# Sum-of-squares gathering for the first two RMS norms, reworked from whole tokens to half-token partial sums

A Trainium2 kernel in Tile, reviewed for correctness before it was run.

## The reference

~~~python
import jax, jax.numpy as jnp
from jax import lax
import numpy as np
D_MODEL = 1024
BATCH = 1
SEQ = 512
DEPTH = 1
MEM_LEN = 256
CONV_W = D_MODEL
CONV_K = 3
SB_HEADS = 8
SB_HEAD_DIM = 128
SB_W = SB_HEADS * SB_HEAD_DIM
Q_BLOCK = 128
X_HEADS = 4
X_HEAD_DIM = D_MODEL // X_HEADS
D_FF = 2816
RMS_EPS = 1e-6
PROJ_SIZES = (CONV_W, CONV_W, CONV_W, SB_W, SB_W, SB_W, D_MODEL, D_MODEL)
kernel_name = 'hybrid_conv_stickbreak_macaron_layer'
def rms_norm(x, g):
    xf = x.astype(jnp.float32)
    y = xf * lax.rsqrt(jnp.mean(xf * xf, axis=-1, keepdims=True) + RMS_EPS)
    return (y * g.astype(jnp.float32)).astype(x.dtype)
def swiglu(x, w_gu, w_down):
    gate, up = jnp.split(x @ w_gu, 2, axis=-1)
    return (jax.nn.silu(gate) * up) @ w_down
def short_conv(x, w):
    c = x.shape[-1]
    return lax.conv_general_dilated(
        x, w[:, None, :].astype(x.dtype), window_strides=(1,), padding=[(CONV_K - 1, 0)],
        dimension_numbers=('NWC', 'WIO', 'NWC'), feature_group_count=c)
def stick_breaking_attention(q, k, v):
    seq = q.shape[2]
    scale = SB_HEAD_DIM ** -0.5
    outs = []
    for blk in range(seq // Q_BLOCK):
        start = blk * Q_BLOCK
        end = start + Q_BLOCK
        z = jnp.einsum('bhqd,bhkd->bhqk', q[:, :, start:end], k[:, :, :end]).astype(jnp.float32) * scale
        t_pos = start + jnp.arange(Q_BLOCK)[:, None]
        s_pos = jnp.arange(end)[None, :]
        causal = s_pos < t_pos
        log_1m_beta = jnp.where(causal, jax.nn.log_sigmoid(-z), 0.0)
        after = lax.cumsum(log_1m_beta, axis=3, reverse=True) - log_1m_beta
        a = jnp.where(causal, jnp.exp(jax.nn.log_sigmoid(z) + after), 0.0)
        outs.append(jnp.einsum('bhqk,bhkd->bhqd', a, v[:, :, :end].astype(jnp.float32)))
    return jnp.concatenate(outs, axis=2).astype(q.dtype)
def memory_cross_attention(hn, mn, w_cq, w_ckv, w_co):
    b, s, _ = hn.shape
    m = mn.shape[1]
    q = (hn @ w_cq).reshape(b, s, X_HEADS, X_HEAD_DIM)
    k, v = jnp.split(mn @ w_ckv, 2, axis=-1)
    k = k.reshape(b, m, X_HEADS, X_HEAD_DIM)
    v = v.reshape(b, m, X_HEADS, X_HEAD_DIM)
    scores = jnp.einsum('bshd,bmhd->bhsm', q, k).astype(jnp.float32) * (X_HEAD_DIM ** -0.5)
    p = jax.nn.softmax(scores, axis=-1)
    o = jnp.einsum('bhsm,bmhd->bshd', p, v.astype(jnp.float32)).astype(hn.dtype)
    return o.reshape(b, s, D_MODEL) @ w_co
def hybrid_mixer(u, w_in, b_gate, conv_w, w_conv_out, w_attn_out, w_o):
    b, s, _ = u.shape
    split_at = np.cumsum(PROJ_SIZES)[:6].tolist()
    cb, cc, cx, q, k, v, gates = jnp.split(u @ w_in, split_at, axis=-1)
    gate_pre = gates + b_gate
    g_conv, g_sb = jnp.split(jax.nn.sigmoid(gate_pre), 2, axis=-1)
    y_conv = cb * short_conv(cc * cx, conv_w)
    to_heads = lambda t: t.reshape(b, s, SB_HEADS, SB_HEAD_DIM).transpose(0, 2, 1, 3)
    y_sb = stick_breaking_attention(to_heads(q), to_heads(k), to_heads(v))
    y_sb = y_sb.transpose(0, 2, 1, 3).reshape(b, s, SB_W)
    merged = g_conv * (y_conv @ w_conv_out) + g_sb * (y_sb @ w_attn_out)
    return merged @ w_o
def setup_inputs(seed: int = 0) -> dict:
    key = jax.random.key(seed)
    ks = jax.random.split(key, 21)
    f32 = jnp.float32
    def dense(k, shape):
        return jax.random.normal(k, shape, f32) * (shape[0] ** -0.5)
    def gain(k):
        return 1.0 + 0.01 * jax.random.normal(k, (D_MODEL,), f32)
    return {
        'x': jax.random.normal(ks[0], (BATCH, SEQ, D_MODEL), f32),
        'mem': jax.random.normal(ks[1], (BATCH, MEM_LEN, D_MODEL), f32),
        'g_ffn1': gain(ks[2]),
        'w_ffn1_gu': dense(ks[3], (D_MODEL, 2 * D_FF)),
        'w_ffn1_down': dense(ks[4], (D_FF, D_MODEL)),
        'g_mix': gain(ks[5]),
        'w_in': dense(ks[6], (D_MODEL, sum(PROJ_SIZES))),
        'b_gate': 0.01 * jax.random.normal(ks[7], (2 * D_MODEL,), f32),
        'conv_w': jax.random.normal(ks[8], (CONV_K, CONV_W), f32) * (CONV_K ** -0.5),
        'w_conv_out': dense(ks[9], (CONV_W, D_MODEL)),
        'w_attn_out': dense(ks[10], (SB_W, D_MODEL)),
        'w_o': dense(ks[11], (D_MODEL, D_MODEL)),
        'g_cross': gain(ks[12]),
        'g_mem': gain(ks[13]),
        'w_cq': dense(ks[14], (D_MODEL, D_MODEL)),
        'w_ckv': dense(ks[15], (D_MODEL, 2 * D_MODEL)),
        'w_co': dense(ks[16], (D_MODEL, D_MODEL)),
        'g_ffn2': gain(ks[17]),
        'w_ffn2_gu': dense(ks[18], (D_MODEL, 2 * D_FF)),
        'w_ffn2_down': dense(ks[19], (D_FF, D_MODEL)),
        'g_final': gain(ks[20]),
    }
def reference(x, mem, g_ffn1, w_ffn1_gu, w_ffn1_down, g_mix, w_in, b_gate, conv_w,
              w_conv_out, w_attn_out, w_o, g_cross, g_mem, w_cq, w_ckv, w_co,
              g_ffn2, w_ffn2_gu, w_ffn2_down, g_final):
    h = x
    for _ in range(DEPTH):
        h = h + 0.5 * swiglu(rms_norm(h, g_ffn1), w_ffn1_gu, w_ffn1_down)
        h = h + hybrid_mixer(rms_norm(h, g_mix), w_in, b_gate, conv_w, w_conv_out, w_attn_out, w_o)
        h = h + memory_cross_attention(rms_norm(h, g_cross), rms_norm(mem, g_mem), w_cq, w_ckv, w_co)
        h = h + 0.5 * swiglu(rms_norm(h, g_ffn2), w_ffn2_gu, w_ffn2_down)
    return rms_norm(h, g_final)
_drawn_inputs = setup_inputs
def setup_inputs(seed=0):
    import zlib
    import numpy as np
    out = dict(_drawn_inputs(seed))
    spreads = {}
    factors = {'g_ffn1': 8.0,
     'g_mix': 6.147,
     'b_gate': 33.378,
     'g_cross': 64.0,
     'g_mem': 64.0,
     'g_ffn2': 64.0,
     'g_final': 34.837}
    for name, (base, spread) in spreads.items():
        noise = np.random.default_rng([zlib.crc32(name.encode()), seed]).standard_normal(out[name].shape)
        drawn = base * np.exp(spread * noise) if base else spread * noise
        out[name] = __import__('jax').numpy.asarray(drawn.astype(out[name].dtype))
    for name, factor in factors.items():
        out[name] = (out[name] * factor).astype(out[name].dtype)
    return out
~~~

## The kernel before

This version gave wrong values:

~~~text
output 0 (1, 512, 1024): relative error 1.562e-01 (under 2e-2 is asked for); farthest at (0, 366, 822): 75.03260040283203 for -11.557685852050781
~~~

Parts that the change does not touch are left out, as marked.

~~~python
from contextlib import ExitStack, contextmanager
import concourse.bass as bass
import concourse.tile as tile
from concourse import mybir
from concourse._compat import with_exitstack
from concourse.masks import make_identity
F32 = mybir.dt.float32
F32R = mybir.dt.float32r
I32 = mybir.dt.int32
AF = mybir.ActivationFunctionType
ALU = mybir.AluOpType
AX = mybir.AxisListType
P = 128
S = 512
D = 1024
KC = D // P
M = 256
FF = 2816
FC = FF // P
HEADS = 8
XH = 4
EPS = 1e-6
G_FFN1, G_MIX, G_CROSS, G_MEM, G_FFN2 = (8 * i for i in range(5))
B_GC, B_GS = 40, 48
CW = 56
NCONST = 80
BLOCKS = tuple((n, min(512, FF - n)) for n in range(0, FF, 512))
# ... lines 28 to 33 left out
PAIRS = _pairs()
UP = (1, 2, 5, 3, 6, 7, 4)
DOWN = (1, 5, 6, 3, 7, 2, 4)
BANK = {1: "A", 2: "B", 3: "C", 4: "A", 5: "C", 6: "A", 7: "A"}
OPENS = (1, 2, 5)
SIDE = (1, 2, 4, 7, 6, 5, 3)
WIDE = 1408
AHEAD = 2
UNITS_AHEAD, LOADS_AHEAD = 4, 5
@with_exitstack
def layer_kernel(ctx, tc, xt, xr, memt, consts, g_final, w_gu1, w_dn1, w_dt1, w_qk, w_v, w_cx, w_cb, w_gate,
                 w_mix, w_o, w_ck, w_cv, w_cq, w_co, w_gu2, w_dn2, w_dt2, out):
    nc = tc.nc
    cpool = ctx.enter_context(tc.tile_pool(name="cpool", bufs=1))
    spool = ctx.enter_context(tc.tile_pool(name="spool", bufs=4))
    psum = ctx.enter_context(tc.tile_pool(name="psum", bufs=8, space=bass.MemoryType.PSUM))
    dram = ctx.enter_context(tc.tile_pool(name="dram", bufs=1, space=bass.MemoryType.DRAM))
    kept = ctx.enter_context(tc.tile_pool(name="kept", bufs=1))
    KEPT = dict(x1=((P, 1024), 4), whi=((P, 1024), 3), wlo=((P, 1024), 3), E=((P, 4, S), 2), A=((P, S), 8),
                first=((P, 1024), 2))
    pools = {}
    def kept_tile(tag, dt=F32):
        shape, n = KEPT[tag]
        return kept.tile(list(shape), dt, tag=tag, name=nm(tag), bufs=n)
    @contextmanager
    def phase(**bufs):
        with ExitStack() as s:
            for name, n in bufs.items():
                pools[name] = s.enter_context(tc.tile_pool(name=nm(name), bufs=n, reuse_waits="tile"))
            yield
    names = {}
    def nm(base):
        names[base] = names.get(base, 0) + 1
        return f"{base}{names[base]}"
    def act_tile(dt=F32):
        return pools["a"].tile([P, S], dt, tag="a", name=nm("a"))
    def front():
        out = [(kept_tile("A", F32R), kept_tile("A", F32R)) for _ in range(4)]
        for _ in range(2):
            t = kept_tile("E", F32R)
            out += [(t[:, 0, :], t[:, 1, :]), (t[:, 2, :], t[:, 3, :])]
        return out
    def wide_tile(dt=F32):
        return pools["a"].tile([P, WIDE], dt, tag="Z", name=nm("w"), bufs=3)
    def bank(shape=(P, S)):
        return psum.tile(list(shape), F32, tag="ps", name=nm("ps"))
    def zbank():
        return psum.tile([P, S], F32, tag="ps", name=nm("z"))
    cst = cpool.tile([P, NCONST], F32, name="cst")
    def col(base, i):
        return cst[:, base + i:base + i + 1]
    ident = cpool.tile([P, P], F32, name="ident")
    ones = cpool.tile([P, P], F32, name="ones")
    nc.gpsimd.memset(ones, 1.0)
    scratch = spool.tile([P, 1], F32, tag="scratch", name="scratch", bufs=1)
# ... lines 89 to 95 left out
    def split_hi(hi, src, scale=None):
        if scale is None:
            nc.scalar.activation(hi, src, AF.Copy)
        else:
            nc.scalar.activation(hi, src, AF.Copy, scale=scale)
    def split_lo(lo, src, hi, scale=None):
        if scale is None:
            nc.vector.tensor_tensor(out=lo, in0=src, in1=hi.bitcast(F32), op=ALU.subtract)
        else:
# ... lines 105 to 130 left out
    def run():
        order = [n for n, s in enumerate(prog) if s[1] is not None]
        blocks = []
        for n in order:
            if not any(b is prog[n][1] for b in blocks):
                blocks.append(prog[n][1])
        raws, parts = [], {}
        def load():
            block = blocks[len(raws)]
            raws.append([])
            for half in range(2):
                raw = kept_tile("x1")
                nc.sync.dma_start(out=raw, in_=block[:, half * 1024:(half + 1) * 1024])
                raws[-1].append(raw)
        def prepare(n):
            _, block, half, width = prog[n]
            at = next(i for i, b in enumerate(blocks) if b is block)
            while len(raws) < min(at + 2, len(blocks)):
                load()
            hi, lo = kept_tile("whi", F32R), kept_tile("wlo", F32R)
            src = raws[at][half]
            split_hi(hi, src)
# ... lines 153 to 155 left out
        for n, (fn, block, _, _) in enumerate(prog):
            want = 0 if n == 0 else used + 1 if block is None else used + 1 + AHEAD
            while ready < min(want, len(order)):
                prepare(order[ready])
                ready += 1
            if block is None:
                fn()
            else:
# ... lines 164 to 179 left out
    def tile_step(block, half, xs, evac, n=S, k0=0, ktot=KC, box=None):
        box = {} if box is None else box
        def fn(hi, lo):
            nk = hi.shape[1]
# ... lines 184 to 208 left out
    class Norm:
        def __init__(self, n=S, room=act_tile):
            self.n, self.acc, self.room = n, None, room
        def square(self, h):
            sq = self.room()[:, :self.n]
            nc.scalar.activation(sq, h, AF.Square)
            return sq
        def add(self, h):
            sq = self.square(h)
            if self.acc is None:
                self.acc = sq
            else:
                nc.vector.tensor_tensor(out=self.acc, in0=self.acc, in1=sq, op=ALU.add)
        def reduce(self, last=None):
            nt = self.n // P
            ps = zbank()
            parts = [self.acc] if last is None else [self.acc, last]
            for part in parts:
                for t in range(nt):
                    nc.tensor.matmul(ps[:, t:t + 1], part[:, t * P:(t + 1) * P], ones[:, 0:1],
                                     start=part is self.acc and t == 0, stop=part is parts[-1],
                                     skip_group_check=True)
            self.newton(ps[:, :nt])
        def newton(self, sums):
            nt = self.n // P
            v = spool.tile([P, nt], F32, tag="nv", name=nm("nv"))
            nc.vector.tensor_scalar(out=v, in0=sums, scalar1=1.0 / D, scalar2=EPS, op0=ALU.mult, op1=ALU.add)
            yi = spool.tile([P, nt], I32, tag="nyi", name=nm("nyi"))
            nc.vector.tensor_scalar(out=yi, in0=v.bitcast(I32), scalar1=1, scalar2=None,
                                    op0=ALU.logical_shift_right)
            y0 = spool.tile([P, nt], I32, tag="ny0", name=nm("ny0"))
            nc.vector.tensor_scalar(out=y0, in0=yi, scalar1=-1.0, scalar2=float(0x5F3759DF),
                                    op0=ALU.mult, op1=ALU.add)
            y = y0.bitcast(F32)
            for _ in range(3):
                a = spool.tile([P, nt], F32, tag="na", name=nm("na"))
                nc.vector.scalar_tensor_tensor(out=a, in0=y, scalar=-0.5, in1=y, op0=ALU.mult, op1=ALU.mult)
                b = spool.tile([P, nt], F32, tag="nb", name=nm("nb"))
                nc.vector.tensor_tensor(out=b, in0=a, in1=v, op=ALU.mult)
                y2 = spool.tile([P, nt], F32, tag="ny", name=nm("ny"), bufs=8)
                nc.vector.scalar_tensor_tensor(out=y2, in0=b, scalar=1.5, in1=y, op0=ALU.add, op1=ALU.mult)
                y = y2
            self.cols = y
# ... lines 252 to 259 left out
        def spread(self, copy=None):
# ... lines 261 to 263 left out
            self.row = act_tile()[:, :self.n]
            if copy is None:
                nc.vector.tensor_copy(out=self.row, in_=ps)
            else:
# ... lines 268 to 275 left out
    class Plan:
# ... lines 277 to 290 left out
        def run(self):
            made = 0
            place = {id(u): n for n, u in enumerate(self.units)}
            for fn, last in self.steps:
                if last is not None:
                    while made < min(place[id(last)] + 1 + UNITS_AHEAD, len(self.units)):
                        x = self.units[made]
# ... lines 298 to 301 left out
    class Weights:
        STARTS = {"x1": 0, "x2": 3, "x3": 2}
# ... lines 304 to 312 left out
        EARLY = {1: ("x1", 1), 2: ("x2", None), 5: ("x1", "x3", "x1"), 3: ("x3", 1), 6: ("x1", "x1", "x2"),
                 7: ("x3", None), 4: ("x2", None)}
        LATE = {**EARLY, 2: ("x2", "x2", "x1"), 6: ("x1", None), 4: ("x1", None)}
        DMA_ONLY = {**EARLY, 5: ("x1", 2), 6: ("x1", 3), 4: ("x1", None)}
# ... lines 317 to 319 left out
        def make(self, i, u):
# ... lines 321 to 327 left out
            if len(then) == 2:
                src, dst = (self.t[k, u] for k in then)
                nc.vector.tensor_tensor(out=dst, in0=dst, in1=src, op=ALU.add)
            elif then[0] is not None:
                nc.gpsimd.dma_start(out=x, in_=self.src[u][then[0]], accum_op=ALU.add)
            return [(hi[:, j:j + self.n], lo[:, j:j + self.n]) for j in range(0, m, self.n)]
    def mm_strassen(ps, sides, units, first, last, **kw):
# ... lines 335 to 341 left out
    def weight_tile(tag, dt=F32):
        if tag in KEPT:
            return kept_tile(tag, dt)
        return pools["w"].tile([P, 1024], dt, tag=tag, name=nm(tag), bufs=xbufs[tag])
    def side_tile(dt=F32R):
        return pools["s"].tile([P, 1024], dt, tag="side", name=nm("s"))
    def up(g, r, w_gu, begin, source, norm):
        plan, parts = Plan(), {}
        spilled = dram.tile([P, 7, len(PAIRS), 256], F32, name=nm("spilled"))
        negr = spool.tile([P, 4], F32, tag="negr", name=nm("negr"))
# ... lines 352 to 354 left out
        def operands():
            x = box["x"] = [kept_tile("E") for _ in range(2)]
            box["a11"], box["a21"], box["a12"], box["a22"] = (x[k][:, :, s:s + 256] for k in range(2) for s in (0, 256))
            return x
# ... lines 359 to 362 left out
        def make_side(i):
            a11, a21, a12, a22 = (box[k] for k in ("a11", "a21", "a12", "a22"))
            hi, lo = (kept_tile("first", F32R), kept_tile("first", F32R)) if i == 1 else (side_tile(), side_tile())
            parts[i] = hi, lo
            if i in (1, 2):
# ... lines 368 to 377 left out
            if i == 5:
                box["v"] = half(weight_tile("wlob"))
                sum_(box["v"], a22, a21, ALU.subtract)
                sum_(a21, a11, a21, ALU.subtract)
                sum_(a11, box["v"], a11, ALU.add)
                sum_(a12, a11, a12, ALU.subtract)
            src = {5: box.get("v"), 3: a12, 6: a11, 7: a21, 4: a22}[i]
            sign = -1.0 if i == 6 else None
            split_hi(half(hi), src, sign)
# ... lines 387 to 390 left out
        def evac_of(n):
            a = {}
            def copy(key, ps, scale, func=AF.Copy):
                a[key] = kept_tile("A")[:, :n]
                nc.scalar.activation(a[key], ps, func, scale=scale)
            def fused(out, ps, scale):
                nc.vector.scalar_tensor_tensor(out=out, in0=ps, scalar=scale, in1=out, op0=ALU.mult, op1=ALU.add)
            def evac(i, t, ps):
                t2 = t + 2
# ... lines 400 to 403 left out
                    fused(a["g", t], ps, plus[t])
                    nc.scalar.activation(a["g", t], a["g", t], AF.Silu)
                elif i == 5:
                    copy(("u", t2), ps, minus[t2])
                elif i == 3:
                    copy(("u", t), ps, minus[t])
                elif i == 6:
                    fused(a["u", t], ps, minus[t])
                    mul(a["g", t], a["g", t], a.pop(("u", t)))
                elif i == 7:
                    fused(a["u", t2], ps, minus[t2])
                elif i == 4:
                    copy(("g", t2), ps, plus[t2], AF.Silu)
                    mul(a["g", t2], a["g", t2], a.pop(("u", t2)))
            return a, evac
        def turn(a, j, m, place):
            e = kept_tile("E").rearrange("p k (a c) -> p (k a) c", c=256)
            for c, (chunk, order) in enumerate(((j, (2, 3, 0, 1)), (j + m, (0, 1, 2, 3)))):
                ps = bank()
                for n, t in enumerate(order):
                    nc.tensor.transpose(out=ps[:, n * P:(n + 1) * P], in_=a["g", t][:, chunk * P:(chunk + 1) * P],
                                        identity=ident)
                nc.scalar.activation(e[:, 2 * c:2 * c + 2, :].rearrange("p k c -> p (k c)"), ps, AF.Copy)
            nc.vector.tensor_tensor(out=e[:, 4:7:2, :], in0=e[:, 1:4:2, :],
                                    in1=e[:, 0:1, :].to_broadcast([P, 2, 256]), op=ALU.subtract)
            nc.vector.tensor_tensor(out=e[:, 5, :], in0=e[:, 6, :], in1=e[:, 1, :], op=ALU.add)
            nc.vector.tensor_tensor(out=e[:, 7, :], in0=e[:, 5, :], in1=e[:, 2, :], op=ALU.subtract)
            nc.gpsimd.dma_start(out=spilled[:, :, place, :], in_=e[:, 1:, :])
        place, late, row = 0, None, 0
        for b, (_, n) in enumerate(BLOCKS):
            per = 1024 // n
            units = 4 // per
            w = Weights(plan, [[w_gu[row + q * units + u] for q in range(4)] for u in range(units)], n,
                        Weights.EARLY if b else Weights.DMA_ONLY,
                        dict(x1="x2" if b == 1 else "x1", x2="x2" if b > 1 else "x1", x3="x3"))
            row += 4 * units
            for x in w.STARTS:
                for u in range(units):
                    w.load(x, u)
            a, evac = evac_of(n)
            turns = dict(zip((1, 2), late)) if late is not None else {}
            if b == 0:
                plan.step(lambda: begin(plan, operands()))
            banks = {}
            def product(i, us, t, banks, n, evac):
                opens, name = i in OPENS, (BANK[i], t)
                if opens:
                    banks[name] = bank((P, n))
                ps = banks[name]
                sides = [tuple(x[:, k * 256 + t * P:k * 256 + (t + 1) * P] for x in parts[i]) for k in range(4)]
                mm_strassen(ps, sides, us, opens, True, skip_group_check=not opens)
                evac(i, t, ps)
            for p, i in enumerate(UP):
                if p in turns:
                    plan.step(turns[p])
                if b == 0:
                    plan.unit(lambda i=i: make_side(i), -1)
                us = [w.unit(i, u) for u in range(units)]
                for t in range(2):
                    plan.steps.append((lambda i=i, us=us, t=t, banks=banks, n=n, evac=evac:
                                       product(i, us, t, banks, n, evac), us[-1]))
            m = n // P // 2
            late = [lambda a=a, j=j, m=m, p=place + j: turn(a, j, m, p) for j in range(m)]
            place += m
        for job in late:
            plan.step(job)
        plan.run()
        return spilled
    def down(spilled, res, w_dn, w_dt, before, done, between={}):
        plan, n = Plan(), len(PAIRS)
        tiles = [[w_dn[q * (n // 2) + u] for q in range(4)] for u in range(n // 2)] + [[w_dt[q] for q in range(4)]]
        w = Weights(plan, tiles, 512, Weights.LATE, dict(x1="x3", x2="x2", x3="x1"))
        banks = {}
        def side(i, a, m):
            box = {}
            def load():
                box["raw"] = side_tile(F32)[:, :m * 256]
                nc.sync.dma_start(out=box["raw"], in_=spilled[:, SIDE.index(i), a:a + m, :].rearrange("p n c -> p (n c)"))
            def make():
                sign = -1.0 if i == 6 else None
                hi, lo = (side_tile(F32R)[:, :m * 256] for _ in range(2))
                split_hi(hi, box["raw"], sign)
                split_lo(lo, box["raw"], hi, sign)
                return hi, lo
            return plan.unit(make, plan.load(load))
        def evac(i, t, ps):
            t2 = t + 2
            tok, half, f = {1: (t, 0, 0.5), 2: (t, 0, 0.5), 5: (t2, 1, -0.5), 3: (t, 1, -0.5), 6: (t, 1, -0.5),
                            7: (t2, 1, -0.5), 4: (t2, 0, 0.5)}[i]
            o = res(tok, half)
            nc.vector.scalar_tensor_tensor(out=o, in0=ps.rearrange("p (m c) -> p m c", c=P), scalar=f, in1=o,
                                           op0=ALU.mult, op1=ALU.add)
            done(i, t)
        def product(i, sd, us, a, m, t):
            opens, name = i in OPENS, (BANK[i], t)
            if opens and a == 0:
                banks[name] = bank()
            ps = banks[name]
            sides = [tuple(x[:, k * 256 + t * P:k * 256 + (t + 1) * P] for x in sd.parts) for k in range(m)]
            mm_strassen(ps, sides, us, opens and a == 0, a + m == n, skip_group_check=not opens)
            if a + m == n:
                evac(i, t, ps)
        cuts = list(range(0, n, 4))
        order = [(i, a) for i in DOWN[:2] for a in cuts[:-1]] + [(i, cuts[-1]) for i in DOWN[:2]]
        order += [(i, a) for i in DOWN[2:] for a in cuts]
        for place, (i, a) in enumerate(order):
            if place == 0:
                plan.step(before)
            m = min(a + 4, n) - a
            sd = side(i, a, m)
            us = []
            for u in range(a // 2, (a + m + 1) // 2):
                for x, first in (("x1", 1), ("x3", 5), ("x2", 2)):
                    if i == first:
                        w.load(x, u)
                us.append(w.unit(i, u))
            for t in range(2):
                plan.steps.append((lambda i=i, sd=sd, us=us, a=a, m=m, t=t: product(i, sd, us, a, m, t), us[-1]))
            if (i, a) in between:
                plan.step(between[i, a])
        plan.run()
    h_all = cpool.tile([P, KC, S // P, P], F32, name="h")
    h = [h_all[:, k].rearrange("p t c -> p (t c)") for k in range(KC)]
    def residual(tok, half):
        return h_all[:, 4 * half:4 * half + 4, tok, :]
    def token(tok):
        return h_all[:, :, tok, :]
    r1, rm = Norm(), Norm()
    xm, room = [None] * KC, []
    def load_x(plan, x):
        order = []
        def start(fn):
            if order:
                with tc.issue_after(order[-1].ins):
                    order.append(fn())
            else:
                order.append(fn())
        def quarter(k, s_):
            start(lambda: nc.sync.dma_start(out=x[k][:, :, s_:s_ + 256],
                                            in_=xt[4 * k:4 * k + 4, :, s_:s_ + 256].rearrange("k p s -> p k s")))
        nc.gpsimd.dma_start(out=cst, in_=consts)
        quarter(0, 0)
        plan.start_loads(2)
        quarter(1, 0)
        plan.start_loads(4)
        quarter(0, 256)
        quarter(1, 256)
        plan.start_loads(6)
        nc.sync.dma_start(out=h_all, in_=xr)
    def squares_of(tok, sums):
        sq = side_tile(F32)
        nc.scalar.activation(sq.rearrange("p (k c) -> p k c", c=P), token(tok), AF.Square, accum_out=sums[:, tok:tok + 1])
    def norm1():
        sums = spool.tile([P, 4], F32, tag="sums1", name="sums0", bufs=2)
        for tok in range(4):
            squares_of(tok, sums)
        r1.newton(sums)
    turned = {}
    def turn_tokens(ms, ts):
        for m in ms:
            if m not in turned:
                turned[m] = bank()
        for t in ts:
            for m in ms:
                nc.tensor.transpose(out=turned[m][:, t * P:(t + 1) * P], in_=h_all[:, m, t, :], identity=ident)
    def split_turned(ms):
        for m in ms:
            ps = turned.pop(m)
            xm[m] = split(ps, col(G_MIX, m), room[(m + 4) % KC])
            nc.scalar.activation(h[m], ps, AF.Copy)
    with phase(s=12, w=1):
        spilled = up(G_FFN1, r1, w_gu1, load_x, None, norm1)
        sums = spool.tile([P, 4], F32, tag="sums1", name="sums1", bufs=2)
        def squares(i, t):
            tok = {2: t, 4: t + 2}.get(i)
            if tok is not None:
                squares_of(tok, sums)
        def upper():
            room.extend(front())
            for m in range(4, KC):
                turn_tokens([m], range(4))
                split_turned([m])
        down(spilled, residual, w_dn1, w_dt1, lambda: None, squares,
             {(2, 8): upper, (4, 4): lambda: turn_tokens(range(4), (0, 1))})
        rm.newton(sums)
    mixer_pools = phase(a=43, c=1)
    mixer_pools.__enter__()
    fence = pools["c"].tile([P, S], F32, name="fence")
    ceil = pools["c"].tile([P, S], F32, name="ceil")
    ones_r = pools["c"].tile([P, P], F32R, name="ones_r")
    negones = pools["c"].tile([P, P], F32R, name="negones")
    negtri = pools["c"].tile([P, P], F32R, name="negtri")
    nc.vector.tensor_scalar(out=ones_r, in0=ones, scalar1=1.0, scalar2=None, op0=ALU.mult)
    def late_constants():
        nc.gpsimd.memset(fence, 1.0)
        nc.gpsimd.affine_select(out=fence[:, :P], in_=fence[:, :P], pattern=[[1, P]], compare_op=ALU.is_gt,
                                fill=0.0, base=0, channel_multiplier=-1)
        nc.gpsimd.affine_select(out=fence[:, 2 * P:], in_=fence[:, 2 * P:], pattern=[[1, 2 * P]],
                                compare_op=ALU.is_gt, fill=0.0, base=-P, channel_multiplier=-1)
        tri = act_tile()[:, :P]
        nc.gpsimd.affine_select(out=tri, in_=ones, pattern=[[-1, P]], compare_op=ALU.is_ge, fill=0.0,
                                base=0, channel_multiplier=1)
        nc.vector.tensor_scalar(out=negones, in0=ones, scalar1=-1.0, scalar2=None, op0=ALU.mult)
        nc.vector.tensor_scalar(out=negtri, in0=tri, scalar1=-1.0, scalar2=None, op0=ALU.mult)
        nc.vector.tensor_scalar(out=ceil, in0=fence, scalar1=1.0e4, scalar2=-1.0e4, op0=ALU.mult, op1=ALU.add)
    row2 = act_tile()
    qk = {}
    def ev_q(hd, ps):
        f = act_tile()
        nc.vector.scalar_tensor_tensor(out=f, in0=ps, scalar=float(P) ** -0.5, in1=rm.row,
                                       op0=ALU.mult, op1=ALU.mult)
        qk["q", hd] = split(f)
    def ev_k(hd, ps):
        f = act_tile()
        mul(f, ps, rm.row)
        qk["k", hd] = split(f)
    qk_blocks = [w_qk[hd] for hd in range(HEADS)]
    def q_step(hd):
        tile_step(qk_blocks[hd], 0, xm, lambda ps: ev_q(hd, ps))
    def k_step(hd):
        tile_step(qk_blocks[hd], 1, xm, lambda ps: ev_k(hd, ps))
    vs = {}
    def values(half):
        def ev(t, ps):
            vs[half, t] = split(ps, rm.cols[:, t:t + 1])
        rows_steps(w_v[half], xm, 4, ev)
    places = {0: (0, slice(0, S), slice(0, S)), 1: (1, slice(P, S), slice(P, S)),
              2: (2, slice(0, 256), slice(256, S)), 3: (2, slice(256, S), slice(256, S))}
    spans = {0: slice(0, S), 1: slice(P, S), 2: slice(0, S)}
    starts = {0: 0, 1: S, 2: 896}
    regions = {0: slice(0, S), 1: slice(S, 896), 2: slice(896, WIDE)}
    fenced = {0: P, 1: P, 2: S}
    zs, sps, ys, yc = {}, {}, [], []
    def scores(hd):
        qh, ql = qk.pop(("q", hd))
        kh, kl = qk.pop(("k", hd))
        z = zs[hd] = {b: zbank() for b in (2, 1, 0)}
        for j in (3, 2, 1, 0):
            b, c, cq = places[j]
            ck = slice(j * P, (j + 1) * P)
            mm3(z[b][:, c], kh[:, ck], kl[:, ck], qh[:, cq], ql[:, cq], j != 2, True, skip_group_check=j == 2)
        t = wide_tile()
        for b in (2, 1, 0):
            nc.scalar.activation(t[:, regions[b]], z[b][:, spans[b]], AF.Abs)
        nc.scalar.activation(t, t, AF.Exp, scale=-1.0)
        nc.scalar.activation(t, t, AF.Ln, bias=1.0)
        for b in (2, 1, 0):
            tb = t[:, regions[b]]
            nc.vector.scalar_tensor_tensor(out=tb, in0=z[b][:, spans[b]], scalar=0.0, in1=tb,
                                           op0=ALU.max, op1=ALU.add)
            f = fenced[b]
            mul(tb[:, :f], tb[:, :f], fence[:, :f])
        hi, lo = wide_tile(F32R), wide_tile(F32R)
        split_hi(hi, t)
        split_lo(lo, t, hi)
        later = act_tile()
        nc.vector.tensor_tensor(out=later[:, 256:], in0=t[:, 896:1152], in1=t[:, 1152:], op=ALU.add)
        after1 = split_some(later, slice(256, S))
        nc.vector.tensor_tensor(out=later[:, 256:], in0=later[:, 256:], in1=t[:, 640:896], op=ALU.add)
        nc.vector.tensor_copy(out=later[:, P:256], in_=t[:, S:640])
        after0 = split_some(later, slice(P, S))
        sps[hd] = t, (hi, lo), (after0, after1)
    av = {}
    def sticks(hd):
        z = zs.pop(hd)
        t, sp, after = sps.pop(hd)
        for b in (2, 1, 0):
            if b == 2:
                sums = [(slice(256, S), negtri, sp, slice(1152, WIDE)), (slice(0, 256), negones, sp, slice(1152, WIDE)),
                        (slice(0, 256), negtri, sp, slice(896, 1152))]
            else:
                c = slice((b + 1) * P, S)
                sums = [(c, negones, after[b], c), (spans[b], negtri, sp, regions[b])]
            for co, lhs, src, ci in sums:
                for part in range(2):
                    nc.tensor.matmul(z[b][:, co], lhs, src[part][:, ci], start=False,
                                     stop=part == 1 and lhs is negtri, skip_group_check=True)
            f = slice(spans[b].start, spans[b].start + fenced[b])
            nc.vector.tensor_tensor(out=z[b][:, f], in0=z[b][:, f], in1=ceil[:, :fenced[b]], op=ALU.min)
            nc.scalar.activation(t[:, regions[b]], z[b][:, spans[b]], AF.Exp)
        ah, al = sp
        split_hi(ah, t)
        split_lo(al, t, ah)
        av[hd] = ah, al
    def gather(hd, late):
        y = bank()
        ah, al = av.pop(hd)
        for j in range(4):
            b, c, cq = places[j]
            c = slice(starts[b] + c.start - spans[b].start, starts[b] + c.stop - spans[b].start)
            vh, vl = vs[hd // 4, j]
            vc = slice((hd % 4) * P, (hd % 4 + 1) * P)
            mm3(y[:, cq], vh[:, vc], vl[:, vc], ah[:, c], al[:, c], j == 0, j == 3)
        if late:
            f = act_tile()
            nc.scalar.activation(f, y, AF.Copy)
            ys.append(f)
        else:
            ys.append(split(y))
    cv = {}
    def ev_cc(ps):
        cv["t"] = act_tile()
        mul(cv["t"], ps, row2)
    def ev_cx(c, ps):
        p = cv["t"]
        mul(p, ps, p)
        s = act_tile()
        nc.vector.tensor_scalar(out=s, in0=p, scalar1=col(CW, 16 + c), scalar2=None, op0=ALU.mult)
        nc.vector.scalar_tensor_tensor(out=s[:, 1:], in0=p[:, :S - 1], scalar=col(CW, 8 + c), in1=s[:, 1:],
                                       op0=ALU.mult, op1=ALU.add)
        nc.vector.scalar_tensor_tensor(out=s[:, 2:], in0=p[:, :S - 2], scalar=col(CW, c), in1=s[:, 2:],
                                       op0=ALU.mult, op1=ALU.add)
        mul(s, s, rm.row)
        cv["s"] = s
    def ev_cb(late, ps):
# ... lines 719 to 722 left out
    def ev_gate(m, j, ps, sig=True):
        t = act_tile()
        mul(t, ps, rm.row)
        gates[m, j] = t
        if sig:
# ... lines 728 to 733 left out
    LATE = 5
    step(hold)
    first = {}
    def first_part(j, ks, hi=None, lo=None):
        if hi is not None:
            first[j] = bank(), hi, lo
        ps, hi, lo = first[j]
# ... lines 741 to 752 left out
    step(lambda: first_part(1, range(4)))
    step(rm.spread_and_release)
    step(late_constants)
    step(lambda: mul(row2, rm.row, rm.row))
    values(0)
    cb_blocks = [w_cb[i] for i in range(KC // 2)]
# ... lines 759 to 776 left out
    def split_late(i):
        for lst in (ys, yc):
            t = kept_tile("first", F32R) if i == 0 else None
            lst[i] = split(lst[i], room=None if t is None else (t[:, :S], t[:, S:]))
    for m in range(1, KC):
        gate_step(m, 0)
# ... lines 783 to 788 left out
    def ev_attn_out(m, ps):
        g, f = gates.pop((m, 1)), gates.pop((m, 0))
        mul(g, g, ps)
        nc.vector.tensor_tensor(out=f, in0=f, in1=g, op=ALU.add)
        mg.append(split(f))
    for m in range(KC):
# ... lines 795 to 798 left out
    def after_mixer(m, ps):
        nc.vector.tensor_tensor(out=h[m], in0=ps, in1=h[m], op=ALU.add)
        if not xc:
            room[:] = front()
        xc.append(split(h[m], col(G_CROSS, m), room[m]))
        rc.add(h[m])
    mx, rmem = [], Norm(M)
    def load_mem():
        for half in range(2):
            t = kept_tile("x1").rearrange("p (k c) -> p k c", c=M)
            nc.sync.dma_start(out=t, in_=memt[:, half * 1024:(half + 1) * 1024].rearrange("p (k c) -> p k c", c=M))
            mx.append(t)
    def split_mem():
        raw = list(mx)
        mx.clear()
        for k in range(KC):
            t = raw[k // 4][:, k % 4, :]
            mx.append(split_narrow(t, col(G_MEM, k)))
            rmem.add(t)
    for i in range(KC // 2):
        block = w_o[i]
# ... lines 820 to 830 left out
    def scales():
        rc.reduce()
        for name, f in (("pos", float(M) ** -0.5), ("neg", -float(M) ** -0.5)):
            scl[name] = spool.tile([P, 4], F32, tag=name, name=name, bufs=1)
# ... lines 835 to 854 left out
    def softmax(hd):
        for two in range(2):
# ... lines 857 to 863 left out
            mxt = spool.tile([P, 2], F32, tag="mxt", name=nm("mxt"))
            nc.vector.reduce_max(out=mxt, in_=sc.rearrange("p (i m) -> p i m", m=M), axis=AX.X)
            nb = spool.tile([P, 2], F32, tag="nb1", name=nm("nb1"))
            mul(nb, mxt, scl["neg"][:, 2 * two:2 * two + 2])
            e = act_tile()
            sm = spool.tile([P, 2], F32, tag="sm", name=nm("sm"))
            for i in range(2):
                nc.scalar.activation(e[:, i * M:(i + 1) * M], sc[:, i * M:(i + 1) * M], AF.Exp, bias=nb[:, i:i + 1],
                                     scale=scl["pos"][:, 2 * two + i:2 * two + i + 1], accum_out=sm[:, i:i + 1])
            rec = spool.tile([P, 2], F32, tag="rec", name=nm("rec"))
            nc.vector.reciprocal(out=rec, in_=sm)
# ... lines 875 to 915 left out
    step(lambda: mix(3))
    rf = Norm(room=lambda: kept_tile("A"))
    def after_cross(m, ps):
        nc.vector.tensor_tensor(out=h[m], in0=ps, in1=h[m], op=ALU.add)
        rf.add(h[m])
    for i in range(KC // 2):
        block = w_co[i]
# ... lines 923 to 926 left out
    with phase(s=12, w=1):
        spilled = up(G_FFN2, rf, w_gu2, lambda plan, x: None, h, rf.reduce)
        gain = kept_tile("E").rearrange("p k c -> p (k c)")[:, :D]
        nc.sync.dma_start(out=gain, in_=g_final.partition_broadcast(P))
        sums2 = spool.tile([P, 8], F32, name="sums2", bufs=1)
# ... lines 932 to 938 left out
        def squares2(i, t):
            tok, half = {2: (t, 0), 3: (t, 1), 7: (t + 2, 1), 4: (t + 2, 0)}.get(i, (None, None))
            if tok is None:
                return
            sq = kept_tile("A")
            nc.scalar.activation(sq.rearrange("p (k c) -> p k c", c=P), residual(tok, half), AF.Square,
                                 accum_out=sums2[:, 4 * half + tok:4 * half + tok + 1])
            if i in (2, 4):
                finish(tok)
        def finish(tok):
            ro = Norm(P)
            both = spool.tile([P, 1], F32, tag="both", name=nm("both"))
            nc.vector.tensor_tensor(out=both, in0=sums2[:, tok:tok + 1], in1=sums2[:, 4 + tok:5 + tok], op=ALU.add)
            ro.newton(both)
            for half in (1, 0):
                c = slice(half * 512, (half + 1) * 512)
                o, gh = residual(tok, half), gain[:, c].rearrange("p (k c) -> p k c", c=P)
                if half:
                    mul(o, o, gh)
                    nc.scalar.activation(o, o, AF.Copy, scale=ro.cols)
                else:
                    nc.vector.scalar_tensor_tensor(out=o, in0=o, scalar=ro.cols, in1=gh, op0=ALU.mult,
                                                   op1=ALU.mult)
                nc.sync.dma_start(out=out[tok][:, c].rearrange("p (k c) -> p k c", c=P), in_=o)
        down(spilled, residual, w_dn2, w_dt2, turn_back, squares2)
def _tiles(w):
    import numpy as np
# ... lines 966 to 968 left out
def _paired(a, b):
    import numpy as np
    k, n = a.shape
    both = np.stack([w.reshape(k // P, P, n // P, P).transpose(2, 1, 0, 3) for w in (a, b)], axis=2)
    return np.ascontiguousarray(both.reshape(n // P, P, -1))
def _quads(w, k1, k2, n1, n2, two):
    import numpy as np
# ... lines 976 to 993 left out
def kernel(**inputs):
# ... lines 995 to 1032 left out
    for name, a in arrays.items():
        a = np.ascontiguousarray(a)
        feed[f"in_{name}"] = a
        args.append(nc.dram_tensor(f"in_{name}", a.shape, mybir.dt.from_np(a.dtype), kind="ExternalInput").ap())
    args.append(nc.dram_tensor("out_t", (S // P, P, D), F32, kind="ExternalOutput").ap())
# ... lines 1038 to 1042 left out
~~~

## The change

The row sums of squares for the first FFN norm and the mixer norm are now gathered per half token instead of per whole token. In the first down projection each half is squared right after the product that completes it: 3 and 2 for tokens t, 7 and 4 for tokens t+2. This way each upper feature half is read before `upper` turns the upper feature half of `h_all` to the other layout. `add_halves` adds the two columns per token before `newton`, and the squares' throwaway output becomes a 512-wide `"A"` tile, as in the last norm.

~~~diff
--- before.py
+++ after.py
@@ -525,10 +525,8 @@
     h_all = cpool.tile([P, KC, S // P, P], F32, name="h")
     h = [h_all[:, k].rearrange("p t c -> p (t c)") for k in range(KC)]
     def residual(tok, half):
         return h_all[:, 4 * half:4 * half + 4, tok, :]
-    def token(tok):
-        return h_all[:, :, tok, :]
     r1, rm = Norm(), Norm()
     xm, room = [None] * KC, []
     def load_x(plan, x):
         order = []
@@ -549,16 +547,22 @@
         quarter(0, 256)
         quarter(1, 256)
         plan.start_loads(6)
         nc.sync.dma_start(out=h_all, in_=xr)
-    def squares_of(tok, sums):
-        sq = side_tile(F32)
-        nc.scalar.activation(sq.rearrange("p (k c) -> p k c", c=P), token(tok), AF.Square, accum_out=sums[:, tok:tok + 1])
+    def squares_of(tok, half, sums):
+        sq = kept_tile("A")
+        nc.scalar.activation(sq.rearrange("p (k c) -> p k c", c=P), residual(tok, half), AF.Square,
+                             accum_out=sums[:, 4 * half + tok:4 * half + tok + 1])
+    def add_halves(sums, n=4):
+        both = spool.tile([P, n], F32, tag="both", name=nm("both"))
+        nc.vector.tensor_tensor(out=both, in0=sums[:, :n], in1=sums[:, 4:4 + n], op=ALU.add)
+        return both
     def norm1():
-        sums = spool.tile([P, 4], F32, tag="sums1", name="sums0", bufs=2)
+        sums = spool.tile([P, 8], F32, tag="sums1", name="sums0", bufs=2)
         for tok in range(4):
-            squares_of(tok, sums)
-        r1.newton(sums)
+            for half in range(2):
+                squares_of(tok, half, sums)
+        r1.newton(add_halves(sums))
     turned = {}
     def turn_tokens(ms, ts):
         for m in ms:
             if m not in turned:
@@ -572,21 +576,21 @@
             xm[m] = split(ps, col(G_MIX, m), room[(m + 4) % KC])
             nc.scalar.activation(h[m], ps, AF.Copy)
     with phase(s=12, w=1):
         spilled = up(G_FFN1, r1, w_gu1, load_x, None, norm1)
-        sums = spool.tile([P, 4], F32, tag="sums1", name="sums1", bufs=2)
+        sums = spool.tile([P, 8], F32, tag="sums1", name="sums1", bufs=2)
         def squares(i, t):
-            tok = {2: t, 4: t + 2}.get(i)
-            if tok is not None:
-                squares_of(tok, sums)
+            part = {2: (t, 0), 3: (t, 1), 7: (t + 2, 1), 4: (t + 2, 0)}.get(i)
+            if part is not None:
+                squares_of(*part, sums)
         def upper():
             room.extend(front())
             for m in range(4, KC):
                 turn_tokens([m], range(4))
                 split_turned([m])
         down(spilled, residual, w_dn1, w_dt1, lambda: None, squares,
              {(2, 8): upper, (4, 4): lambda: turn_tokens(range(4), (0, 1))})
-        rm.newton(sums)
+        rm.newton(add_halves(sums))
     mixer_pools = phase(a=43, c=1)
     mixer_pools.__enter__()
     fence = pools["c"].tile([P, S], F32, name="fence")
     ceil = pools["c"].tile([P, S], F32, name="ceil")
~~~

## The check

The check is the build for the chip, then a run in the instruction-level simulator with its race detector on. The run must end, and the outputs must be finite and agree with the reference within bounds. The ways it can end:

A. it passes
B. a data race: two accesses to the same memory (SBUF, PSUM or DRAM) that nothing orders, a PSUM bank conflict among them
C. a semaphore race: a wait that different increments can meet, or an increment or clear that is not ordered with a wait and can change what the wait sees
D. deadlock or hang: instructions wait on each other for ever, whether the build finds the cycle, the simulator stops, or the run times out
E. NaN or inf turns up in an output or on the way
F. wrong values: finite, but they differ from the reference by more than the check allows
G. a read of memory that was never written or still holds another tile's data, or an access out of bounds
H. the build refuses the kernel: no space, an operand or instruction that the hardware rules do not allow, or a check of the builder such as low-precision accumulation
I. the chip stops the program with an error

## The review, before the run

**Why the old values were wrong.** `DOWN = (1, 5, 6, 3, 7, 2, 4)`, and `upper` runs after `(2, 8)`. It transposes chunks 4..7 and overwrites them with `nc.scalar.activation(h[m], ps, AF.Copy)`. The old `squares_of` at product 4 then read all of token t+2, whose upper half was already feature-major. The worst element, row 366, lies in token tile 2, which agrees.

**Read order in the new code: safe.** By `evac`, half 1 of t is final at 3, half 1 of t+2 at 7, half 0 of t at 2, and half 0 of t+2 at 4. The new map matches. Only `(t + 2, 0)` is read after `upper`, and `upper` touches chunks 4..7 only. `split_turned` for chunks 0..3 comes later in program order, so Tile tracks that dependency.

**Shapes and columns: safe.** `residual(tok, half)` is [P, 4, 128], and `sq` is [P, 512] viewed the same way. The accumulator column `4 * half + tok` covers 0..7 exactly once, and `add_halves` reads `[:, :4]` and `[:, 4:8]`. Tag `"both"` has four slots and takes the larger of its shapes. The `sums1` tiles keep `bufs=2`.

**Slots of tag `"A"`: the doubtful place.** `KEPT` gives `A=((P, S), 8)`.

- In `norm1`, eight `"A"` tiles are only written, so each slot frees after its Square. No wait there can close a cycle.
- Products 3, 7 and 2 in `down` take six more transient tiles before `upper`. These are also fine.
- `upper` calls `room.extend(front())`. `front` makes four pairs of `kept_tile("A", F32R)`, which is eight tiles, then two `"E"` tiles.
- For m = 4..7, `room[(m + 4) % KC]` is `room[0..3]`, exactly the four `"A"` pairs. `upper` therefore first writes all eight `"A"` tiles as the hi/lo parts of `xm[4..7]`. No `"A"` slot is left.
- `(4, 8)` comes later. `evac(4, t, ps)` calls `done`, then `squares_of(t + 2, 0, sums)`, which asks for `kept_tile("A")`: a ninth tile, then a tenth.

First writes of one tag follow code order, so this Square cannot take its slot ahead of `xm[4..7]`. It needs one of those tiles to be released. They are operands of the mixer's q, k, v, convolution and gate projections: `tile_step(qk_blocks[hd], 0, xm, ...)`, `rows_steps(w_v[half], xm, 4, ev)`, and the convolution and gate steps. Each is released only after its last reader, deep in the mixer.

**Can those projections finish without the Square?** `rm.newton(add_halves(sums))` needs sum columns 2 and 3, which the blocked Squares write. `rm.cols` and `rm.row` follow from it. The visible q, k, v and gate evacuations use one or the other: `ev_q` and `ev_k` use `rm.row`, `values` uses `rm.cols`, and `ev_gate` uses `rm.row`. The PSUM pool has `bufs=8`, all eight banks per the Trainium skill's "PSUM — Partial Sum Buffer". The eight heads' q and k outputs alone are 16 banks, so matmuls stop for want of an evacuation.

The cycle is: Square waits for an `"A"` slot, which waits for the last reader of `xm[4..7]`, which waits for a PSUM bank, which waits for `rm`, which waits for `sums`, which waits for the Square. The old code avoided it by using `side_tile(F32)`, from a pool of 12 that `upper` does not fill. `squares2` uses `"A"` safely because its `down` call has no `upper` step.

**Others.** No new PSUM use, manual semaphore or DMA appears. `token` is removed, and no visible use remains. A hidden one would stop the build, but that is unlikely.

**Least trusted:** `sq = kept_tile("A")` when reached from product 4 of the first `down`.

A 0.05, B 0.01, C 0.005, D 0.87, E 0.005, F 0.025, G 0.01, H 0.02, I 0.005

Forecast: D

## The result

The version deadlocked.

~~~text
DeadlockException: Deadlock detected!
Tile A71_2912 (needed by I-2913, InstActivation from kernel.py::553) is waiting for a slot of tag 'A' of pool 'kept' (bufs=8); all of that tag's slots are held by A63_2780, A64_2781, A65_2782, A66_2783, A67_2784, A68_2785, A69_2786, A70_2787.
Tile whi77_3145 (needed by I-3147, InstActivation from kernel.py::98) is waiting for a slot of tag 'whi' of pool 'kept' (bufs=3); all of that tag's slots are held by whi74_2991, whi75_3028, whi76_3109.
Tile x131_3175 (needed by I-3176, InstDMACopy from kernel.py::143) is waiting for a slot of tag 'x1' of pool 'kept' (bufs=4); all of that tag's slots are held by x127_3107, x128_3141, x129_3143, x130_3173.
If the tiles on a line above must be live at the same time, raise bufs= for their tag or give some of them another tag.
  line 1042, in kernel: with tile.TileContext(nc) as tc:
~~~

## The repair

A later version passed the same check. Against the failing version:

~~~diff
--- before.py
+++ after.py
@@ -543,19 +543,19 @@
         quarter(0, 0)
         plan.start_loads(2)
         quarter(1, 0)
         plan.start_loads(4)
         quarter(0, 256)
         quarter(1, 256)
         plan.start_loads(6)
         nc.sync.dma_start(out=h_all, in_=xr)
     def squares_of(tok, half, sums):
-        sq = kept_tile("A")
+        sq = side_tile(F32)[:, :S]
         nc.scalar.activation(sq.rearrange("p (k c) -> p k c", c=P), residual(tok, half), AF.Square,
                              accum_out=sums[:, 4 * half + tok:4 * half + tok + 1])
     def add_halves(sums, n=4):
         both = spool.tile([P, n], F32, tag="both", name=nm("both"))
         nc.vector.tensor_tensor(out=both, in0=sums[:, :n], in1=sums[:, 4:4 + n], op=ALU.add)
         return both
     def norm1():
         sums = spool.tile([P, 8], F32, tag="sums1", name="sums0", bufs=2)
         for tok in range(4):
@@ -935,26 +935,23 @@
         sums2 = spool.tile([P, 8], F32, name="sums2", bufs=1)
         def turn_back():
             for m in range(KC):
                 ps = bank()
                 for t in range(4):
                     nc.tensor.transpose(out=ps[:, t * P:(t + 1) * P], in_=h[m][:, t * P:(t + 1) * P],
                                         identity=ident)
                 nc.scalar.activation(h[m], ps, AF.Copy)
         def squares2(i, t):
-            tok, half = {2: (t, 0), 3: (t, 1), 7: (t + 2, 1), 4: (t + 2, 0)}.get(i, (None, None))
-            if tok is None:
-                return
-            sq = kept_tile("A")
-            nc.scalar.activation(sq.rearrange("p (k c) -> p k c", c=P), residual(tok, half), AF.Square,
-                                 accum_out=sums2[:, 4 * half + tok:4 * half + tok + 1])
+            part = {2: (t, 0), 3: (t, 1), 7: (t + 2, 1), 4: (t + 2, 0)}.get(i)
+            if part is not None:
+                squares_of(*part, sums2)
             if i in (2, 4):
-                finish(tok)
+                finish(part[0])
         def finish(tok):
             ro = Norm(P)
             both = spool.tile([P, 1], F32, tag="both", name=nm("both"))
             nc.vector.tensor_tensor(out=both, in0=sums2[:, tok:tok + 1], in1=sums2[:, 4 + tok:5 + tok], op=ALU.add)
             ro.newton(both)
             for half in (1, 0):
                 c = slice(half * 512, (half + 1) * 512)
                 o, gh = residual(tok, half), gain[:, c].rearrange("p (k c) -> p k c", c=P)
                 if half:
~~~

## Which parts matter

Each of these was run through the same check:

- only the part of the repair at lines 552 to 552 (from `sq = kept_tile("A")`) of the failing version: passed the check
- only the part of the repair at lines 944 to 951 (from `tok, half = {2: (t, 0), 3: (t, 1), 7: (t + 2, 1), 4: (t + 2, 0)}.get(i`) of the failing version: deadlocked, as before

## Why

**The fault.** The changed `squares_of` takes its throwaway output from `sq = kept_tile("A")`. `KEPT` gives that tag eight slots. In the first `down`, `upper` uses all eight for data that must live far into the mixer.

**Code order.** The holders come first. `upper` runs after `(2, 8)` and calls `room.extend(front())`. `front` makes four pairs of `kept_tile("A", F32R)`. For m = 4..7, `room[(m + 4) % KC]` is `room[0]` to `room[3]`, so `split_turned` fills all eight with the parts of `xm[4]` to `xm[7]`.

The waiter comes later. `DOWN` ends in product 4, and its evacuation at the last cut calls `done`, then `squares_of`.

The readers of `xm` come last: `tile_step(qk_blocks[hd], 0, xm, ...)`, `rows_steps(w_v[half], xm, 4, ev)` and others in the mixer.

**Tie to the message.** The waiting instruction is at line 553, the Square in `squares_of`. The holders are A63_2780 to A70_2787. Their ids are consecutive, with no instruction number between them, and the eight `"A"` tiles in a row from `front` give exactly that.

The names fit too. Six blocks in `up` at eight tiles each give 48, if two per block sit in the left-out lines. `norm1` adds eight, and products 3, 7 and 2 add two each, which makes 62. Tiles 63 to 70 are then `front`'s, and A71 is the Square of product 4 with t = 0, token 2.

**The cycle.** The Square waits for an `"A"` slot. The slots wait for the last readers of `xm[4..7]`. The mixer cannot finish without `rm`: `ev_q` and `ev_k` use `rm.row`, and `values` uses `rm.cols`. `rm.newton(add_halves(sums))` needs the column that the Square writes.

A second tie runs the same way. The Square reads chunks 0..3 of `h_all`. `split_turned` on those chunks, whose call is in left-out lines, would overwrite them with `nc.scalar.activation(h[m], ps, AF.Copy)`. That copy must come after the Square.

The other two lines of the message look like the backlog of the mixer's weight stream. Line 98 is the copy in `split_hi`, and line 143 is the DMA in `load`. On that reading the held `whi` tiles wait for matmuls, and the held `x1` tiles wait for splits.

**The repair.** Only line 552 matters: with that part alone the kernel passed. `side_tile(F32)[:, :S]` draws from the 12 slots of tag `"side"`. Those tiles are read inside the same `down`, by products that need nothing from the Square, so no slot waits on the mixer. The wait on the mixer is gone, so this is a cure.

The rewrite of `squares2` at lines 944 to 951 is tidying. Alone it still deadlocked. With line 552 alone, `squares2` keeps its `"A"` tiles and passes, because its `down` has no `upper` step.

**Not settled.** The message lists no tile waiting for tag `ps`. If its list is complete, no ready write was short of a PSUM bank. The mixer may have stopped because later bank tiles queue behind the one for `rm.spread_and_release`, which needs `rm`. Left-out lines hide which reader of `xm[4..7]` is last. Raising the `"A"` slots, as the tool offers, was not run.

## On a chip

The build stopped here, so this version gave no program to run on a chip. If the same waits were issued they could never be met, and the Trainium skill's "Debugging Trainium Hangs" names an unsatisfiable set of dependencies or semaphore waits as a cause of kernel hangs; not run.

## The review in hindsight

The forecast and the place were right. The deciding step was counting the tag against code order: `front` takes all eight `"A"` slots, then product 4 "asks for `kept_tile("A")`: a ninth tile, then a tenth". Following `sums` into `rm` showed that the mixer steps which read the eight holders need the waiter's result for their evacuations. The comparison with `side_tile(F32)` pointed at what became the repair, and the remark that `squares2` is safe was borne out by the run of line 552 alone.

One link is enough as an argument, since sixteen outputs cannot fit in eight banks without evacuation, but the message does not show it as what stopped the build. The review closes the cycle through banks: "The eight heads' q and k outputs alone are 16 banks, so matmuls stop for want of an evacuation." The tool lists waiters for `A`, `whi` and `x1`, and none for `ps`. The visible order puts `step(rm.spread_and_release)` before `values(0)`, so the queue of first writes within the bank tag could stop the matmuls with banks still free. The cycle through `rm` holds either way.

## What to carry to other kernels

When a scratch write moves to another tile tag, list every holder of that tag at each call of the helper, and place the holders' last readers in code order. If the holders take all of that tag's slots, and all those readers come after the scratch write and need its result, directly or through what must run before them, the slots can never be freed, however short the scratch tile's own life is. A tag that is safe for the same helper in one phase can be full in another, so check each caller separately: here `"A"` served `norm1` and deadlocked `squares`.
